# A change to a kernel

A Trainium2 kernel in raw Bass. Each change is traced through the code before it is run; then its result is given, and at the end why.

## The inputs

From the reference program:

~~~python
D_MODEL = 1024
BATCH = 1
SEQ = 1024
DEPTH = 2
GRID_W = 64
CTX_LEN = 256
HEAD_DIM = 64
EPS = 1e-6
NEG_INF = -1e30
A_HEADS = 8
A_KV_HEADS = 2
A_GROUP = A_HEADS // A_KV_HEADS
A_WINDOW = 128
A_BLOCK = 128
A_WIDTH = A_HEADS * HEAD_DIM
A_KV_WIDTH = A_KV_HEADS * HEAD_DIM
ROPE_BASE = 10000.0
B_GROUPS = 4
B_WIDTH = B_GROUPS * HEAD_DIM
CONV_W = 3
R_HEADS = 4
R_WIDTH = R_HEADS * HEAD_DIM
R_CHUNK = 128
F_GROUPS = 4
F_WIDTH = F_GROUPS * HEAD_DIM
N_BRANCH = 4
IN_NAMES = ("a_q", "a_k", "a_v", "a_z", "b_u", "b_b", "b_c", "b_z", "r_q", "r_k", "r_v", "r_z", "f_u", "f_z", "merge")
IN_SIZES = (A_WIDTH, A_KV_WIDTH, A_KV_WIDTH, A_WIDTH, B_WIDTH, B_WIDTH, B_WIDTH, B_WIDTH,
            R_WIDTH, R_WIDTH, R_WIDTH, R_WIDTH, F_WIDTH, F_WIDTH, N_BRANCH * D_MODEL)
IN_WIDTH = sum(IN_SIZES)
CTX_KV_NAMES = ("a_k", "a_v", "r_k", "r_v")
kernel_name = "hybrid_gated_branch_diffusion_trunk"
_drawn_inputs = setup_inputs
def setup_inputs(seed: int = 0) -> dict:
    key = jax.random.key(seed)
    ks = jax.random.split(key, 18)
    f32 = jnp.float32
    def nrm(k, shape, scale):
        return jax.random.normal(k, shape, f32) * scale
    decay_base = jnp.log(2.0 ** (5.0 + jnp.arange(R_HEADS, dtype=f32)) - 1.0)
    return {
        "x": nrm(ks[0], (BATCH, SEQ, D_MODEL), 1.0),
        "c": nrm(ks[1], (BATCH, D_MODEL), 1.0),
        "ctx": nrm(ks[2], (BATCH, CTX_LEN, D_MODEL), 1.0),
        "c_ctx": nrm(ks[3], (D_MODEL,), 1.0),
        "w_ada": nrm(ks[4], (DEPTH, D_MODEL, 3 * D_MODEL), 0.5 * D_MODEL ** -0.5),
        "b_ada": nrm(ks[5], (DEPTH, 3 * D_MODEL), 0.02),
        "norm_pre": 1.0 + nrm(ks[6], (DEPTH, D_MODEL), 0.05),
        "norm_post": 1.0 + nrm(ks[7], (DEPTH, D_MODEL), 0.05),
        "w_in": nrm(ks[8], (DEPTH, D_MODEL, IN_WIDTH), D_MODEL ** -0.5),
        "attn_sink": nrm(ks[9], (DEPTH, A_HEADS), 0.5),
        "conv_w": nrm(ks[10], (DEPTH, CONV_W, B_WIDTH), CONV_W ** -0.5),
        "conv_b": nrm(ks[11], (DEPTH, B_WIDTH), 0.02),
        "ret_decay": decay_base + nrm(ks[12], (DEPTH, 2, R_HEADS), 0.1),
        "w_o_attn": nrm(ks[13], (DEPTH, A_WIDTH, D_MODEL), A_WIDTH ** -0.5),
        "w_o_conv": nrm(ks[14], (DEPTH, B_WIDTH, D_MODEL), B_WIDTH ** -0.5),
        "w_o_ret": nrm(ks[15], (DEPTH, R_WIDTH, D_MODEL), R_WIDTH ** -0.5),
        "w_o_fourier": nrm(ks[16], (DEPTH, F_WIDTH, D_MODEL), F_WIDTH ** -0.5),
        "w_out": nrm(ks[17], (DEPTH, D_MODEL, D_MODEL), D_MODEL ** -0.5),
    }
def setup_inputs(seed=0):
    import zlib
    import numpy as np
    out = dict(_drawn_inputs(seed))
    spreads = {}
    factors = {'norm_post': 2.73, 'attn_sink': 8.0, 'conv_b': 8.0}
    for name, (base, spread) in spreads.items():
        noise = np.random.default_rng([zlib.crc32(name.encode()), seed]).standard_normal(out[name].shape)
        drawn = base * np.exp(spread * noise) if base else spread * noise
        out[name] = __import__('jax').numpy.asarray(drawn.astype(out[name].dtype))
    for name, factor in factors.items():
        out[name] = (out[name] * factor).astype(out[name].dtype)
    return out
~~~

## The kernel

This version passes the check below. Parts that the changes do not touch are left out, as marked.

~~~python
from contextlib import ExitStack
import concourse.bass as bass
from concourse import mybir
import numpy as np
F32 = mybir.dt.float32
F32R = mybir.dt.float32r
BF16 = mybir.dt.bfloat16
ALU = mybir.AluOpType
ACT = mybir.ActivationFunctionType
AX = mybir.AxisListType
P = 128
D = 1024
KT = D // P
SEQ = 1024
# ... lines 15 to 17 left out
HD = 64
# ... lines 19 to 21 left out
RH = 4
SCALE = HD ** -0.5
UNIT = 512
RING = 4
LOOK = 3
ADA_AHEAD = 5
SBUF_START = 16512
# ... lines 29 to 34 stand in the diff
        self.layer, self.ctx, self.full = layer, ctx, full
        self.s = 1 if ctx else 0
        self.T = CTX if ctx else SEQ
        self.BW = min(512, self.T)
        self.NB = self.T // self.BW
        self.NT = self.T // P
        self.TB = self.BW // P
class Count:
    def __init__(self, eng):
        self.eng, self.n, self.i, self.per = eng, {}, None, {}
    def now(self, name, more=0):
        v = self.n.get(name, 0) + more
        if self.i is not None and self.per.get(name):
            return self.i * self.per[name] + v
        return v
    def take(self, name, by=1):
        self.n[name] = self.n.get(name, 0) + by
        return self.now(name)
    def up(self, name, by=1):
        self.n[name] = self.n.get(name, 0) + by
        return by
    def skip(self, name, by):
        self.n[name] = self.n.get(name, 0) + by
    def loop(self, times, body, **per):
        before = dict(self.n)
# ... lines 60 to 104 left out
def trunk(nc, a, out):
    with ExitStack() as ctx:
# ... lines 107 to 110 left out
        hT = [at("hT_hi", [P, KT, SEQ], 0, F32R), at("hT_lo", [P, KT, SEQ], 8192, F32R)]
        Z = 16384
        z_pass = {0: at("z_x", [P, 2, ZT, 512], Z), 1: at("z_c", [P, 1, ZT, 256], Z)}
        RAW = Z + 2 * ZT * 512
        raw = at("w_raw", [P, RING, UNIT], RAW)
        w_hi = at("w_hi", [P, RING, UNIT], RAW + 2048, F32R)
        w_lo = at("w_lo", [P, RING, UNIT], RAW + 4096, F32R)
        W = RAW + 6144
# ... lines 119 to 178 left out
        rk = at("r_kT", [P, 2, SEQ], W + 4096)
        rv = at("r_v", [P, 8, 2, P], W + 6144)
        r_prev = at("r_prev", [P, 8, RH, HD], W + 8192)
        r_inc = at("r_inc", [P, 8, RH, HD], W + 10240)
        r_kz = at("r_kzeta", [P, 2, RH, 2, HD], W + 12288)
        xi = at("r_xi", [P, RH, P], W + 13312)
        dt_ = at("r_decay", [P, RH, P], W + 13824)
# ... lines 186 to 206 left out
        ps = ctx.enter_context(nc.psum_tensor("ps", [P, 8, 512], F32))
# ... lines 208 to 210 left out
        names = (
# ... lines 212 to 217 left out
            "proj_out", "raw_free", "v_turned",
            "score", "max_own", "max", "prob", "one_over", "prob_scaled", "probT", "probT_high", "probT_saved", "pv",
            "a_split_high", "a_split", "v_high", "q_high", "q_split", "out_low", "out_sum", "gated",
            "ret_exp", "ret_qx", "k_turned", "kz", "inc", "inc_saved", "sT", "sc", "ret_y", "ret_y_saved",
# ... lines 222 to 226 left out
        sem = {n: ctx.enter_context(nc.semaphore(n)) for n in names}
# ... lines 228 to 237 left out
        def pe_goes_on(eng, tally):
            eng.drain().then_inc(ended["pe"], tally.up("ended_pe"))
            tally.skip("ended_act", 1)
            tally.skip("ended_dve", 1)
        passes = []
        for layer in range(DEPTH):
            passes.append(Pass(layer, True, layer < DEPTH - 1))
# ... lines 245 to 251 stand in the diff
                    raw_no[n, t] = len(raw_no)
                if t in (A_V, R_V, R_V + 1):
                    turned_no[n, t] = len(turned_no)
            p.n = n
            p.units = 2 * len(p.tiles)
            p.stage = passes[n - 1].stage + passes[n - 1].stages if n else 1
            p.stages = 8 if p.full else 3
            if p.full:
                p.units += (2 if p.ctx else 16) + p.NB * (12 * KT + 2 * KT)
            units += p.units
        total_units = units
        def outside_in(p):
            return [c for k in range(p.NT // 2) for c in (k, p.NT - 1 - k)]
        def turned_at(n, count):
            first = 5 * 512 + 512 - P if n % 2 and count == 5 else (6 if n % 2 else 4) * 512
            return [((first + j * P) // 512, (first + j * P) % 512) for j in range(count)]
        def turned_view(n, count):
            first = turned_at(n, count)[0]
            start = (first[0] - 4) * 512 + first[1]
            return ps[:, 4:7, :].rearrange("p a n -> p (a n)")[:, start:start + count * P].rearrange(
                "p (j n) -> p j n", n=P)
        def results(p, b):
            if b < p.NB - 1:
                return y_first[:, :, 0:512], x_post_first[:, :, 0:512]
            return y_post[:, :, :], x_post[:, :, :]
        def token_tile(p, t):
# ... lines 278 to 283 stand in the diff
        def _(eng):
            tally = Count(eng)
# ... lines 286 to 300 left out
            def cols(w, k0, col, kk=4):
                return w[k0 * P:(k0 + kk) * P, bass.ds(eng.snap(col), P)].rearrange("(k p) n -> p k n", p=P)
            k4 = {"k": 4, "n": P}
            def tiles(l, first, count):
                w = a["w_in"][l]
                def body(i):
                    for t in range(2):
                        for u in range(2):
                            load(cols(w, 4 * u, i * (2 * P) + (first + t) * P), k4)
                rounds(count // 2, body, 4)
# ... lines 311 to 329 left out
            def merge(p, b):
                l = p.layer
                wo = ((a["w_o_attn"][l], 0), (a["w_o_rest"][l], 0), (a["w_o_rest"][l], 2), (a["w_o_rest"][l], 2))
                def body(i):
                    for j in range(4):
                        for u in range(2):
                            load(cols(a["w_in"][l], 4 * u, i * P + (MERGE + 8 * j) * P), k4)
                        load(cols(*wo[j], i * P), k4)
                rounds(KT, body, 12)
                for half in range(2):
                    for k in range(KT):
                        load(a["w_out"][l][k * P:(k + 1) * P, half * 512:(half + 1) * 512])
                        n = half * KT + k
                        if l + 1 < DEPTH and not p.ctx and b == p.NB - 1 and n % 3 == 2 and n // 3 < ADA_AHEAD:
                            if n // 3 == 0:
                                eng.wait_ge(sem["tot_done"], KT * sum(q.NB for q in passes[:p.n + 1] if q.full))
                                eng.wait_ge(sem["x_out"], 16 * (sum(q.NT for q in passes[:p.n + 1] if q.full) - p.TB))
                            ada(l + 1, n // 3)
            for p in passes:
                l = p.layer
                if not p.full:
                    tiles(l, A_K, 2)
                    modulation(p)
                    tiles(l, R_K, 4)
                    continue
                tiles(l, A_Q, 2)
# ... lines 356 to 364 stand in the diff
        def _(eng):
            tally = Count(eng)
            eng.sem_inc(sem["w_split"], tally.up("w_split", RING))
            def low(r):
                eng.wait_ge(sem["w_high"], tally.take("w_high"))
                eng.tensor_tensor(w_lo[:, r, :], raw[:, r, :], w_hi[:, r, :].bitcast(F32),
                                  ALU.subtract).then_inc(sem["w_split"], tally.up("w_split"))
            unit = [0]
            def low_parts(last):
                while unit[0] % RING and unit[0] < last:
                    low(unit[0] % RING)
                    unit[0] += 1
                rounds = (last - unit[0]) // RING
                def body(i):
                    for r in range(RING):
                        low(r)
                if rounds:
                    tally.loop(rounds, body, w_high=RING, w_split=RING)
                    unit[0] += RING * rounds
                while unit[0] < last:
                    low(unit[0] % RING)
                    unit[0] += 1
            def attention(p):
                groups = p.NT * 2
# ... lines 389 to 393 left out
                for n in range(p.NT * HEADS):
                    qb = n // HEADS
                    w = CTX + (0 if p.ctx else (3 - (qb == 0) - (qb == p.NT - 1)) * P)
# ... lines 397 to 400 left out
                        gated(n // 4 - 1)
                gated(groups - 1)
# ... lines 403 to 408 stand in the diff
            def norm(p):
                for b in range(p.NB):
                    for k in range(0, KT, 2):
                        eng.wait_ge(sem["hT_high"], tally.take("hT_high"))
                        c = slice(b * p.BW, (b + 1) * p.BW)
                        eng.tensor_tensor(hT[1][:, k, c], n_tmp[:, k % 4, 0:p.BW], hT[0][:, k, c].bitcast(F32),
                                          ALU.subtract).then_inc(sem["hT_low"], tally.up("hT_low"))
                        tally.skip("hT_high", 1)
            first = 0
            for p in passes:
                low_parts(first + LOOK)
                norm(p)
# ... lines 421 to 428 stand in the diff
        def _(eng):
            tally = Count(eng)
            eng.sem_inc(sem["w_used"], tally.up("w_used", RING))
            eng.sem_inc(sem["ret_y"], tally.up("ret_y", 2))
            tally.skip("w_split", RING)
            unit = [0]
            def mm(dst, lhsT, rhs, start, stop):
                return eng.matmul(dst, lhsT, rhs, start=start, stop=stop)
            def slot():
                eng.wait_ge(sem["w_split"], tally.take("w_split"))
                unit[0] += 1
                return (unit[0] - 1) % RING
            def three(dst, a_hi, a_lo, b_hi, b_lo, start, stop):
                mm(dst, a_hi, b_hi, start, False)
                mm(dst, a_hi, b_lo, False, False)
                return mm(dst, a_lo, b_hi, False, stop)
            def modulation(l):
# ... lines 446 to 449 left out
                for k in range(KT):
                    eng.wait_ge(ada_in[k], 16 * (l + 1))
                    for n in range(6):
                        ins = mm(ps[0:2, n, :], sT[:, :, k], w_ada[:, k, n * 512:(n + 1) * 512], k == 0, k == KT - 1)
# ... lines 454 to 468 left out
            def project(p, count, first=False, between=None):
                def body(i, first=False):
                    for t in range(2):
                        if between and t:
                            between()
                        eng.wait_ge(sem["proj_out"], tally.take("proj_out"))
                        for u in range(2):
                            r = slot()
                            for b in range(p.NB):
                                if first and t == 0:
                                    for name in ("hT_low", "hT_low_odd"):
                                        eng.wait_ge(sem[name], tally.now(name, KT // 2 * b + 2 * u + 2))
                                for k in range(4):
                                    kk, at_ = 4 * u + k, slice(b * p.BW, (b + 1) * p.BW)
                                    w = slice(k * P, (k + 1) * P)
                                    last = three(ps[:, 2 * t + b, 0:p.BW], w_hi[:, r, w], w_lo[:, r, w],
                                                 hT[0][:, kk, at_], hT[1][:, kk, at_], kk == 0, kk == KT - 1)
                            last.then_inc(sem["w_used"], tally.up("w_used"))
                if between:
                    body(0)
                    count -= 2
                if first:
                    body(0, True)
                    tally.skip("hT_low", KT // 2 * p.NB)
                    tally.skip("hT_low_odd", KT // 2 * p.NB)
# ... lines 494 to 499 stand in the diff
                    eng.wait_ge(sem["raw_free"], 2 + raw_no[p.n, before] + 1)
                src = buf[raw_no[p.n, t] % 2]
                for n in range(p.NT):
# ... lines 503 to 505 left out
            def attention(p):
                steps = [(qb, h) for qb in range(p.NT) for h in range(HEADS)]
                def window(qb):
                    if p.ctx:
                        return 0, 0
                    return max(qb - 1, 0), min(qb + 1, p.NT - 1) + 1
                def scores(n):
# ... lines 513 to 519 left out
                    if hi > lo:
                        L = (hi - lo) * P
                        parts = []
                        if lo < qb:
                            parts.append((512 - L, 0))
                        if hi - 1 > qb:
                            parts.append((512 - P, 1))
# ... lines 527 to 531 left out
                    mm(ps[:, c + 1, 0:CTX], q, kc[:, kv, 1, :], False, True).then_inc(sem["score"], tally.up("score"))
# ... lines 533 to 545 left out
                def values(n):
# ... lines 547 to 549 left out
                    if pair == 0:
                        if tally.now("out_sum"):
                            eng.wait_ge(sem["out_sum"], tally.now("out_sum"))
                        tally.skip("out_sum", 1)
                    dst, heads = ps[:, 7, pair * 2 * P:(pair + 1) * 2 * P], slice(2 * pair, 2 * pair + 2)
                    for j in range(count):
                        v = vx[:, lo + j, kv, :, :] if j < hi - lo else vc[:, j - (hi - lo), kv, :, :]
                        mm(dst, v, pT_hi[:, j, heads, :], j == 0, False)
                        last = mm(dst, v, pT_lo[:, j, heads, :], False, j == count - 1)
# ... lines 559 to 563 left out
                for n in range(len(steps) + 1):
# ... lines 565 to 568 left out
                    if n > 1 and n % 2 == 1:
                        eng.wait_ge(sem["probT_saved"], tally.now("probT_saved", 1))
# ... lines 571 to 607 stand in the diff
                        dst = ps[:, 2 + i % 2, h * HD:(h + 1) * HD]
                        v = rv[:, n, h // 2, h % 2 * HD:h % 2 * HD + HD]
                        mm(dst, r_sc[:, i % 2, h, :], v, True, False)
                        last = mm(dst, r_qx[:, i % 2, h, :], r_prev[:, n, h, :], False, True)
# ... lines 612 to 617 stand in the diff
                            for t in range(p.TB):
                                last = eng.transpose(ps[:, 4 + 2 * j + b, t * P:(t + 1) * P],
                                                     r_y[:, b * p.TB + t, 2 * j:2 * j + 2, :], ident[:, :])
                            last.then_inc(sem["ret_yT"], tally.up("ret_yT"))
                project(p, 2, between=turn_outputs)
            def fourier(p):
                eng.wait_ge(sem["proj_out"], 2 + tile_no[p.n, F_U + 1] + 1)
# ... lines 625 to 627 left out
                for n in range(p.NT):
                    eng.wait_ge(sem["four_done"], tally.take("four_done"))
                    for j in range(2):
                        u = f_u[:, j, n * P:(n + 1) * P] if p.ctx else f_fold[:, j, n // 4, n % 4 * P:(n % 4 + 1) * P]
                        last = mm(ps[:, 4 + n % 2, j * 256:(j + 1) * 256], u, f_bd[:, :], True, True)
                    last.then_inc(sem["four"], tally.up("four"))
                eng.wait_ge(sem["four_done"], tally.now("four_done", 2))
                parts = 1 if p.ctx else 2
                for part in range(parts):
                    for n in range(p.NT // parts):
                        for c in range(2):
                            if not p.ctx or c == 0:
                                r = slot()
                            w = slice(c * p.BW, (c + 1) * p.BW) if p.ctx else slice(0, 512)
                            m = p.NT // parts * part + n
# ... lines 643 to 646 left out
                            if not p.ctx or c == 1:
                                last.then_inc(sem["w_used"], tally.up("w_used"))
            def merge(p, b):
                at_ = slice(b * p.BW, (b + 1) * p.BW)
                if b:
                    eng.wait_ge(sem["y_out"], tally.now("y_out", 1 - p.TB))
                def body(i, first=False):
                    for j, (tile, count) in enumerate(BRANCH):
                        eng.wait_ge(sem["gate"], tally.take("gate"))
                        for u in range(2):
                            r = slot()
                            for k in range(4):
                                kk, w = 4 * u + k, slice(k * P, (k + 1) * P)
                                last = three(ps[:, j % 2, 0:p.BW], w_hi[:, r, w], w_lo[:, r, w],
                                             hT[0][:, kk, at_], hT[1][:, kk, at_], kk == 0, kk == KT - 1)
                            last.then_inc(sem["w_used"], tally.up("w_used"))
# ... lines 663 to 668 left out
                        for k in range(count):
                            kk = k + (2 if j == 3 else 0)
# ... lines 671 to 674 left out
                        last.then_inc(sem["w_used"], tally.up("w_used"))
                body(0, True)
                tally.loop(KT - 1, body, gate=4, w_split=12, w_used=12, opart_free=4)
                for half in range(2):
# ... lines 679 to 682 left out
                    for k in range(KT):
# ... lines 684 to 686 left out
                        for t in range(p.TB):
                            w = slice(t * P, (t + 1) * P)
                            last = three(ps[:, 4 - 4 * half + t, :], tot[0][:, k, w], tot[1][:, k, w],
                                         w_hi[:, r, :], w_lo[:, r, :], k == 0, k == KT - 1)
                        last.then_inc(sem["w_used"], tally.up("w_used"))
            stage_end(eng, tally, "pe")
            for p in passes:
# ... lines 694 to 698 left out
                if not p.full:
                    project(p, 2, True)
                    turn_values(p, A_V, None)
                    project(p, 4)
                    turn_values(p, R_V, A_V)
                    turn_values(p, R_V + 1, R_V)
                    stage_end(eng, tally, "pe")
                    states(p)
                    stage_end(eng, tally, "pe")
                    continue
                project(p, 6, True)
                turn_values(p, A_V, None)
                project(p, 4)
                stage_end(eng, tally, "pe")
                attention(p)
                pe_goes_on(eng, tally)
                eng.wait_ge(sem["prob"], tally.now("prob", 2))
# ... lines 716 to 731 stand in the diff
                    merge(p, b)
                if p.ctx:
# ... lines 734 to 740 left out
        def _(eng):
            tally = Count(eng)
            eng.sem_inc(sem["proj_out"], tally.up("proj_out", 2))
            eng.sem_inc(sem["prob"], tally.up("prob", 2))
            eng.sem_inc(sem["inc_saved"], tally.up("inc_saved", 2))
            eng.sem_inc(sem["ret_y_saved"], tally.up("ret_y_saved", 2))
            eng.sem_inc(sem["gate"], tally.up("gate", 2))
            tally.skip("hT_pre", 4)
            tally.skip("ret_y", 2)
            tally.skip("w_used__done", RING)
            split = [0]
            def act(dst, src, func=ACT.Copy, **kw):
                return eng.activation(dst, src, func, **kw)
            def split_high(count):
                for _ in range(count):
# ... lines 756 to 760 left out
                    eng.wait_ge(sem["w_used"], tally.take("w_used"))
                    act(w_hi[:, r, :], raw[:, r, :]).then_inc(sem["w_high"], tally.up("w_high"))
# ... lines 763 to 803 left out
            def root(p, b):
                at_ = slice(b * p.TB, (b + 1) * p.TB)
                eng.wait_ge(sem["mean"], tally.take("mean"))
                act(n_stat[:, 2, at_], n_stat[:, 1, at_], ACT.Sqrt).then_inc(sem["root"], tally.up("root"))
# ... lines 808 to 811 left out
            def norm(p):
                for b in range(p.NB):
                    for k in range(KT):
                        eng.wait_ge(sem["hT_pre"], tally.take("hT_pre"))
                        act(hT[0][:, k, b * p.BW:(b + 1) * p.BW], n_tmp[:, k % 4, 0:p.BW]).then_inc(sem["hT_high"], tally.up("hT_high"))
                        if b + 1 < p.NB and k % 2:
                            square(p, p.TB + k // 2)
                    if b + 1 < p.NB:
                        root(p, 1)
            def evacuate(p, t, dst, func=ACT.Copy):
                split_high(2)
                if dst is None:
                    eng.wait_ge(sem["raw_free"], tally.take("raw_free"))
                    dst = buf[raw_no[p.n, t] % 2][:, 0:p.T]
# ... lines 826 to 832 stand in the diff
                    eng.activation(vx[:, 4 * b:4 * b + 4, :, 0, :], ps[:, 4 + b, :].rearrange(
                        "p (t k d) -> p t k d", k=2, d=HD), ACT.Copy).then_inc(sem["v_high"], tally.up("v_high"))
            def tile_range(p, first, last):
                for t in range(first, last):
                    for z0, zt, count in ((A_Z, Z_A, 4), (B_Z, Z_B, 2), (R_Z, Z_R, 2), (F_Z, Z_F, 2)):
                        if z0 <= t < z0 + count:
                            evacuate(p, t, z_tile(p, zt + t - z0)[:, :, 0, :], ACT.Silu)
                            break
                    else:
                        dst = None
                        if B_U <= t < B_C:
                            dst = (c_u if t < B_B else c_b)[:, t % 2, 0:p.T]
                        elif F_U <= t:
                            dst = f_u[:, t - F_U, 0:p.T]
                        evacuate(p, t, dst)
            def attention(p):
                steps = [(qb, h) for qb in range(p.NT) for h in range(HEADS)]
                def width(qb):
                    return 0 if p.ctx else (3 - (qb == 0) - (qb == p.NT - 1)) * P
                def queries(m):
                    qb, kv = m // 2, m % 2
                    for hh in range(2):
                        rows, t = slice(hh * HD, hh * HD + HD), slice(2 * kv, 2 * kv + 2)
                        last = eng.activation(qs[rows, qb % 2, t, hh, :], qT[rows, t, qb * P:(qb + 1) * P], ACT.Copy)
# ... lines 857 to 875 left out
                def low_half():
# ... lines 877 to 879 left out
                    tally.skip("out_sum", 1)
# ... lines 881 to 900 left out
            def decay_tables():
                eng.wait_ge(sem["ret_in"], tally.now("ret_in"))
                for h in range(RH):
                    act(xi[:, h, :], r_tab[:, 4, :], ACT.Exp, scale=lgd[:, h:h + 1]).then_inc(sem["act_own"], tally.up("act_own"))
                for h in range(RH):
# ... lines 906 to 914 stand in the diff
                def squares(i):
                    eng.wait_ge(sem["ret_mean"], tally.take("ret_mean"))
                    for h in range(RH):
                        if tally.now("ret_square"):
                            eng.wait_ge(sem["ret_square"], tally.now("ret_square"))
                        act(r_sq[:, :], r_y[:, order[i], h, :], ACT.Square,
                            accum_out=r_stat[:, 3, order[i] * RH + h:order[i] * RH + h + 1]).then_inc(
                                sem["ret_square"], tally.up("ret_square"))
                for i, n in enumerate(order):
                    eng.wait_ge(sem["ret_y"], tally.take("ret_y"))
                    for h in range(RH):
                        ins = act(r_y[:, n, h, :], ps[:, 2 + i % 2, h * HD:(h + 1) * HD],
                                  accum_out=r_stat[:, 0, n * RH + h:n * RH + h + 1])
                        ins.then_inc(sem["ret_y_saved"], tally.up("ret_y_saved")) if h == RH - 1 else ins.then_inc(
                            sem["act_own"], tally.up("act_own"))
                    if i > 1:
# ... lines 931 to 936 stand in the diff
            def fourier(p):
                for n in range(p.NT):
# ... lines 939 to 941 left out
                tally.skip("w_used__done", 2 if p.ctx else 16)
            def gated_high(p, b):
                for tile, count in BRANCH:
                    src = z_pass[p.s][:, b, tile:tile + count, :]
                    act(yT[1][0][:, tile:tile + count, 0:p.BW], src).then_inc(sem["y_hi"], tally.up("y_hi"))
            def sources(p, b):
                src = (a["ctx"][0] if p.ctx else a["x"][0]) if p.layer == 0 else (c_mid if p.ctx else x_mid)
                dst = (out[0] if p.layer == DEPTH - 1 else x_mid) if not p.ctx else c_mid
                rows = slice(b * p.BW, (b + 1) * p.BW)
                return [m[rows, :].rearrange("(t p) n -> p t n", p=P) for m in (src, dst)]
# ... lines 952 to 956 left out
            def merge(p, b):
# ... lines 958 to 963 left out
                def body(i, first=False):
                    for j in range(4):
# ... lines 966 to 968 left out
                        eng.wait_ge(sem["w_used"], tally.take("w_used__done", 2))
                        eng.wait_ge(sem["opart_free"], tally.take("opart_free"))
                        act(tmp[:, j % 2, 0:p.BW], ps[:, j % 2, 0:p.BW], ACT.Sigmoid).then_inc(sem["gate"], tally.up("gate"))
# ... lines 972 to 976 left out
                def out_squares(half):
                    eng.wait_ge(sem["w_used"], tally.take("w_used__done", 8))
# ... lines 979 to 1000 left out
            for p in passes:
# ... lines 1002 to 1007 left out
                if not p.full:
                    after = passes[p.n + 1]
                    tokens(after, 0)
                    for n, t in enumerate(p.tiles):
                        tile_range(p, t, t + 1)
# ... lines 1013 to 1016 left out
                    states(p)
# ... lines 1018 to 1021 left out
                tile_range(p, A_Q, A_Z)
                if not p.ctx:
                    values_high(p)
                tile_range(p, A_Z, B_U)
# ... lines 1026 to 1029 left out
                tile_range(p, B_U, B_B)
                decay_tables()
                tile_range(p, B_B, R_Q)
# ... lines 1033 to 1045 stand in the diff
                    merge(p, b)
                if p.ctx:
                    squares(passes[p.n + 1], 0)
                send(p, p.NB - 1)
# ... lines 1050 to 1052 left out
        def _(eng):
# ... lines 1054 to 1059 left out
            tally.skip("w_used__done", RING)
            tally.skip("prob", 2)
            tally.skip("gate", 2)
            tally.skip("inc_saved", 2)
            tally.skip("ret_y_saved", 2)
# ... lines 1065 to 1116 left out
            def scaled(p, b):
                at_ = slice(b * p.TB, (b + 1) * p.TB)
                eng.wait_ge(sem["square"], tally.take("square", p.TB))
                eng.tensor_scalar(n_stat[:, 1, at_], n_stat[:, 0, at_], 1.0 / D, EPS, ALU.mult, ALU.add).then_inc(sem["mean"], tally.up("mean"))
                eng.wait_ge(sem["root"], tally.take("root"))
                eng.reciprocal(n_stat[:, 0, at_], n_stat[:, 2, at_]).then_inc(sem["dve_own"], tally.up("dve_own"))
# ... lines 1123 to 1125 left out
            def norm(p):
                for b in range(p.NB):
                    c = slice(b * p.BW, (b + 1) * p.BW)
                    def low(k):
                        eng.wait_ge(sem["hT_high"], tally.take("hT_high", 2))
                        tt(hT[1][:, k, c], n_tmp[:, k % 4, 0:p.BW], hT[0][:, k, c].bitcast(F32), ALU.subtract).then_inc(sem["hT_low_odd"], tally.up("hT_low_odd"))
# ... lines 1132 to 1145 left out
            def placed(p, t):
                eng.wait_ge(sem["proj_out"], 2 + tile_no[p.n, t] + 1)
# ... lines 1148 to 1170 left out
            def a_keys(p):
# ... lines 1172 to 1190 left out
                for b in range(p.NB):
                    eng.wait_ge(sem["v_high"], tally.take("v_high"))
                    at_ = slice(4 * b, 4 * b + 4)
                    name = "raw_free" if b == p.NB - 1 else "dve_own"
                    tt(vx[:, at_, :, 1, :], ps[:, 4 + b, :].rearrange("p (t k d) -> p t k d", k=2, d=HD),
                       vx[:, at_, :, 0, :].bitcast(F32), ALU.subtract).then_inc(sem[name], tally.up(name))
# ... lines 1197 to 1201 left out
            def attention(p):
# ... lines 1203 to 1205 left out
                def queries(m):
                    qb, kv = m // 2, m % 2
                    eng.wait_ge(sem["q_high"], tally.take("q_high"))
                    for hh in range(2):
                        rows, t = slice(hh * HD, hh * HD + HD), slice(2 * kv, 2 * kv + 2)
# ... lines 1211 to 1242 left out
                def add_halves(g):
# ... lines 1244 to 1246 left out
                    for half in range(2):
                        rows = slice(half * HD, half * HD + HD)
# ... lines 1249 to 1281 left out
            def convolution(p):
# ... lines 1283 to 1299 left out
                for j in range(2):
                    placed(p, B_Z + j)
                    zz = z_tile(p, Z_B + j)[:, :, 0, :]
                    tt(zz, zz, c_y[:, j, 0:p.T].rearrange("p (b n) -> p b n", b=p.NB)).then_inc(sem["dve_own"], tally.up("dve_own"))
            def decay_tables():
# ... lines 1305 to 1309 left out
                tt(dt_[:, :, :], r_e[:, :, 0, :], r_e[:, :, 1, :], ALU.add).then_inc(sem["dve_own"], tally.up("dve_own"))
            def scan(p, d, s):
                rows = slice(d * HD, (d + 1) * HD)
                order = list(range(p.NT))[::-1] if d else list(range(p.NT))
                new = r_prev[rows, order[s + 1], :, :] if s + 1 < p.NT else state_c[rows, :, :]
                for h in range(RH):
                    eng.scalar_tensor_tensor(new[:, h, :], r_prev[rows, order[s], h, :], gch[rows, h:h + 1],
                                             r_inc[rows, order[s], h, :], ALU.mult, ALU.add).then_inc(
                                                 sem["dve_own"], tally.up("dve_own"))
            def states(p):
                for d in range(2):
                    rows = slice(d * HD, (d + 1) * HD)
                    dst = r_prev[rows, d * (p.NT - 1), :, :]
                    (eng.memset(dst, 0.0) if p.ctx else eng.tensor_copy(dst, state_c[rows, :, :])).then_inc(sem["dve_own"], tally.up("dve_own"))
                def taken(i):
                    eng.wait_ge(sem["inc_saved"], tally.take("inc_saved"))
                    eng.wait_ge(sem["dve_own"], tally.now("dve_own"))
# ... lines 1327 to 1333 stand in the diff
                    if i > 1:
                        taken(i - 2)
                for i in range(p.NT - 2, p.NT):
                    taken(i)
            def last_states(p, i):
                s = p.NT // 2 + i
                if s < (p.NT if p.ctx else p.NT - 1):
# ... lines 1341 to 1343 left out
            def retention(p):
                order = outside_in(p)[::-1]
                def center(i):
                    n = order[i]
                    m = slice(n * RH, (n + 1) * RH)
# ... lines 1349 to 1353 left out
                for i, n in enumerate(order):
                    eng.wait_ge(sem["sT"], tally.take("sT"))
                    if i > 1:
# ... lines 1357 to 1363 stand in the diff
                    if i > 1:
                        center(i - 2)
                for i in range(p.NT - 2, p.NT):
                    center(i)
                tally.skip("ret_y", 2)
                m = p.NT * RH
# ... lines 1370 to 1375 left out
                for b in range(p.NB):
                    g, c = slice(b * p.TB * RH, (b + 1) * p.TB * RH), slice(b * p.TB, (b + 1) * p.TB)
                    y = r_y[:, c, :, :].rearrange("p c h d -> p (c h) d")
                    tt(y, y, r_stat[:, 0, g].unsqueeze(2).to_broadcast([P, p.TB * RH, HD])).then_inc(sem["ret_norm"], tally.up("ret_norm"))
                def fold(j):
                    if not p.ctx:
                        placed(p, F_U + j)
                        first, second = f_u[:, j, 0:512], f_u[:, j, 512:1024]
# ... lines 1384 to 1389 stand in the diff
                        zz = z_pass[p.s][:, b, Z_R + j, :]
                        tt(zz, ps[:, 4 + 2 * j + b, 0:p.BW], zz).then_inc(sem["ret_done"], tally.up("ret_done"))
                fold(1)
            def fourier(p):
                for n in range(p.NT):
                    eng.wait_ge(sem["four_hi"], tally.take("four_hi"))
# ... lines 1396 to 1402 stand in the diff
                        if not p.ctx:
                            places = places[:, :, part::2]
# ... lines 1405 to 1411 stand in the diff
                    tt(yT[1][1][:, tile:tile + count, 0:p.BW], z_pass[p.s][:, b, tile:tile + count, :],
                            yT[1][0][:, tile:tile + count, 0:p.BW].bitcast(F32), ALU.subtract).then_inc(sem["y_split"], tally.up("y_split"))
            def merge(p, b):
                tmp = tmp_blk[b]
                eng.wait_ge(sem["y_split"], tally.now("y_split"))
                acc = tmp[:, 2, 0:p.BW]
                def body(i):
                    for j in range(4):
                        eng.wait_ge(sem["gate"], tally.take("gate"))
                        eng.wait_ge(sem["w_used"], tally.take("w_used__done", 3))
                        g, o = tmp[:, j % 2, 0:p.BW], ps[:, 2 + j % 2, 0:p.BW]
# ... lines 1423 to 1425 left out
                        else:
                            t = tmp[:, 3, 0:p.BW]
# ... lines 1428 to 1431 left out
                    eng.tensor_copy(tot[0][:, bass.ds(i, 1), 0:p.BW], acc.unsqueeze(1)).then_inc(sem["dve_own"], tally.up("dve_own"))
                    eng.wait_ge(sem["dve_own"], tally.now("dve_own"))
                    tt(tot[1][:, bass.ds(i, 1), 0:p.BW], acc.unsqueeze(1),
                            tot[0][:, bass.ds(i, 1), 0:p.BW].bitcast(F32), ALU.subtract).then_inc(sem["tot_done"], tally.up("tot_done"))
                    eng.wait_ge(sem["tot_done"], tally.now("tot_done"))
                tally.loop(KT, body, gate=4, w_used__done=12, opart_free=4, dve_own=4, tot_done=1)
# ... lines 1438 to 1441 left out
                for half in range(2):
                    eng.wait_ge(sem["w_used"], tally.take("w_used__done", KT))
# ... lines 1444 to 1455 left out
                for t in range(p.TB):
                    at_ = slice(2 * t, 2 * t + 2)
                    eng.scalar_tensor_tensor(x[:, at_, :], y[:, at_, :], stat[:, 1, t:t + 1], x[:, at_, :], ALU.mult, ALU.add).then_inc(sem["x_new"], tally.up("x_new"))
            constants()
            stage_end(eng, tally, "dve")
            for p in passes:
# ... lines 1462 to 1465 left out
                if not p.full:
# ... lines 1467 to 1469 left out
                    tally.skip("w_used__done", 2 * len(p.tiles))
                    stage_end(eng, tally, "dve")
                    states(p)
# ... lines 1473 to 1488 left out
                for j in range(2):
                    to(p, R_Q + j, halves(qd[:, 2 * j, 0:p.T], qd[:, 2 * j + 1, 0:p.T]))
                r_keys(p)
                stage_end(eng, tally, "dve")
                states(p)
# ... lines 1494 to 1500 stand in the diff
                    merge(p, b)
                if p.ctx:
# ... lines 1503 to 1524 left out
~~~

## The check

Each version is built for the chip and then run in the instruction-level simulator with its race detector on. The run must end, and the outputs must be finite and agree with the reference within bounds. A version can fail by a data race, a semaphore race, a deadlock, NaN or inf, wrong values, a read of memory that it has not written, or a refusal by the build. The simulator fills memory that was never written with NaN and refuses most reads of bytes that still belong to an earlier tile.

## Change 1, to the kernel above

~~~diff
--- before.py
+++ after.py
@@ -29,6 +29,7 @@
 A_Q, A_K, A_V, A_Z, B_U, B_B, B_C, B_Z, R_Q, R_K, R_V, R_Z, F_U, F_Z, MERGE = (
     0, 4, 5, 6, 10, 12, 14, 16, 18, 20, 22, 24, 26, 28, 30)
 Z_A, Z_B, Z_R, Z_F, ZT = 0, 4, 6, 8, 10
+FILL = (R_Z, R_Z + 1, F_Z, F_Z + 1)
 BRANCH = ((Z_A, 4), (Z_B, 2), (Z_R, 2), (Z_F, 2))
 class Pass:
     def __init__(self, layer, ctx, full):
@@ -245,7 +246,7 @@
             passes.append(Pass(layer, False, True))
         units, tile_no, raw_no, turned_no = 0, {}, {}, {}
         for n, p in enumerate(passes):
-            p.tiles = list(range(MERGE)) if p.full else [A_K, A_V, R_K, R_K + 1, R_V, R_V + 1]
+            p.tiles = [*range(R_Z), *FILL, F_U, F_U + 1] if p.full else [A_K, A_V, R_K, R_K + 1, R_V, R_V + 1]
             for t in p.tiles:
                 tile_no[n, t] = len(tile_no)
                 if t < A_Z or B_C <= t < B_Z or R_Q <= t < R_Z:
@@ -278,6 +279,8 @@
             return x_first[:, t, :] if not p.ctx and t < p.TB else x_tile[:, t % p.TB, :]
         def z_tile(p, tile, count=1):
             return z_pass[p.s][:, 0:p.NB, tile:tile + count, :]
+        def fill_bank(p, t):
+            return 6 - 2 * (tile_no[p.n, t] % 2)
         def banks(first, p):
             return ps[:, first:first + p.NB, 0:p.BW]
         @block.sync
@@ -356,9 +359,9 @@
                 if p.ctx:
                     modulation(p)
                 tiles(l, A_Q + 2, F_U - 2)
+                tiles(l, F_Z, 2)
                 tiles(l, F_U, 2)
                 fourier(p)
-                tiles(l, F_Z, 2)
                 for b in range(p.NB):
                     merge(p, b)
         @block.gpsimd
@@ -403,6 +406,8 @@
             def retention(p):
                 eng.wait_ge(ended["dve"], p.stage + 5)
                 for i, n in enumerate(outside_in(p)[::-1]):
+                    if i == 2:
+                        low_parts(first + 2 * R_Z + 6 + LOOK)
                     eng.wait_ge(sem["ret_y"], tally.take("ret_y"))
                     eng.tensor_tensor(r_qx[:, i % 2, :, :], qd[:, :, n * P:(n + 1) * P], xi[:, :, :],
                                       ALU.mult).then_inc(sem["ret_qx"], tally.up("ret_qx"))
@@ -421,8 +426,9 @@
                 if p.full:
                     low_parts(first + 2 * B_U + LOOK)
                     attention(p)
-                    low_parts(first + 2 * F_U + LOOK)
+                    low_parts(first + 2 * R_Z + 4 + LOOK)
                     retention(p)
+                    low_parts(first + 2 * R_Z + 6 + LOOK)
                 first += p.units
             low_parts(total_units)
         @block.tensor
@@ -494,6 +500,24 @@
                     count -= 2
                 if count:
                     tally.loop(count // 2, body, proj_out=2, w_split=4, w_used=4)
+            def filler(p):
+                for t in FILL:
+                    eng.wait_ge(sem["proj_out"], tally.take("proj_out"))
+                    for u in range(2):
+                        r = slot()
+                        for b in range(p.NB):
+                            at_ = slice(b * p.BW, (b + 1) * p.BW)
+                            for k in range(4):
+                                kk, w = 4 * u + k, slice(k * P, (k + 1) * P)
+                                last = three(ps[:, fill_bank(p, t) + b, 0:p.BW], w_hi[:, r, w], w_lo[:, r, w],
+                                             hT[0][:, kk, at_], hT[1][:, kk, at_], kk == 0, kk == KT - 1)
+                                if k == 3 and b == p.NB - 1:
+                                    last.then_inc(sem["w_used"], tally.up("w_used"))
+                                if k % 2:
+                                    yield
+            def fill_in(fill, parts):
+                for _ in range(parts):
+                    next(fill, None)
             def turn_values(p, t, before):
                 eng.wait_ge(sem["proj_out"], 2 + tile_no[p.n, t] + 1)
                 if before is not None:
@@ -571,37 +595,41 @@
                         values(n - 2)
                 eng.wait_ge(sem["probT_saved"], tally.now("probT_saved", 2))
                 values(len(steps) - 1)
-            def states(p):
+            def states(p, fill=None):
                 order = outside_in(p)
                 def turn_keys(i):
                     for j in range(2):
-                        last = eng.transpose(ps[:, 4 + i % 2, j * P:(j + 1) * P],
+                        last = eng.transpose(ps[:, i % 2, j * P:(j + 1) * P],
                                              rk[:, j, order[i] * P:(order[i] + 1) * P], ident[:, :])
                     last.then_inc(sem["k_turned"], tally.up("k_turned"))
                 turn_keys(0)
                 for i, n in enumerate(order):
                     if i + 1 < p.NT:
                         turn_keys(i + 1)
+                    if fill:
+                        fill_in(fill, 8 * p.NB // p.NT)
                     eng.wait_ge(sem["kz"], tally.take("kz"))
                     eng.wait_ge(sem["inc_saved"], tally.take("inc_saved"))
                     for h in range(RH):
                         v = rv[:, n, h // 2, h % 2 * HD:h % 2 * HD + HD]
-                        last = mm(ps[:, 6 + i % 2, h * HD:(h + 1) * HD], r_kz[:, i % 2, h, :, :], v, True, True)
+                        last = mm(ps[:, 2 + i % 2, h * HD:(h + 1) * HD], r_kz[:, i % 2, h, :, :], v, True, True)
                     last.then_inc(sem["inc"], tally.up("inc"))
-            def retention(p):
+                eng.wait_ge(sem["inc_saved"], tally.now("inc_saved", 2))
+            def retention(p, fill):
                 order = outside_in(p)[::-1]
                 def scores(i):
                     c = slice(order[i] * P, (order[i] + 1) * P)
                     for h in range(RH):
                         rows = slice(h % 2 * HD, h % 2 * HD + HD)
-                        last = mm(ps[:, i % 2 + 4 * (h % 2), h // 2 * P:(h // 2 + 1) * P], rk[rows, h // 2, c],
+                        last = mm(ps[:, h % 2, h // 2 * P:(h // 2 + 1) * P], rk[rows, h // 2, c],
                                   qd[rows, h, c], True, True)
                     last.then_inc(sem["sT"], tally.up("sT"))
                 scores(0)
                 for i, n in enumerate(order):
+                    eng.wait_ge(sem["sc"], tally.take("sc"))
                     if i + 1 < p.NT:
                         scores(i + 1)
-                    eng.wait_ge(sem["sc"], tally.take("sc"))
+                    fill_in(fill, 4 * p.NB // p.NT)
                     eng.wait_ge(sem["ret_qx"], tally.take("ret_qx"))
                     eng.wait_ge(sem["ret_y_saved"], tally.take("ret_y_saved"))
                     for h in range(RH):
@@ -612,6 +640,7 @@
                     last.then_inc(sem["ret_y"], tally.up("ret_y"))
                 eng.wait_ge(sem["ret_y_saved"], tally.now("ret_y_saved", 2))
                 def turn_outputs():
+                    eng.wait_ge(sem["proj_out"], 2 + tile_no[p.n, F_Z + 1] + 1)
                     for b in range(p.NB):
                         eng.wait_ge(sem["ret_norm"], tally.take("ret_norm"))
                         for j in range(2):
@@ -716,16 +745,17 @@
                 project(p, 8)
                 pe_goes_on(eng, tally)
                 project(p, 6)
+                fill = filler(p)
+                fill_in(fill, 2 * p.NB)
                 turn_values(p, R_V, A_V)
+                fill_in(fill, 2 * p.NB)
                 turn_values(p, R_V + 1, R_V)
-                project(p, 2)
                 stage_end(eng, tally, "pe")
-                states(p)
-                retention(p)
+                states(p, fill)
+                retention(p, fill)
                 pe_goes_on(eng, tally)
                 eng.wait_ge(sem["ret_done"], tally.take("ret_done", 2 * p.NB))
                 fourier(p)
-                project(p, 2)
                 pe_goes_on(eng, tally)
                 eng.wait_ge(sem["proj_out"], tally.now("proj_out", 2))
                 for b in range(p.NB):
@@ -826,7 +856,7 @@
                 if len(dst.shape) == 2:
                     dst = dst.rearrange("p (b n) -> p b n", b=p.NB)
                 eng.wait_ge(sem["w_used"], tally.take("w_used__done", 2))
-                act(dst, banks(2 * (tile_no[p.n, t] % 2), p), func).then_inc(sem["proj_out"], tally.up("proj_out"))
+                act(dst, banks(fill_bank(p, t) if t in FILL else 2 * (tile_no[p.n, t] % 2), p), func).then_inc(sem["proj_out"], tally.up("proj_out"))
             def values_high(p):
                 eng.wait_ge(sem["v_turned"], turned_no[p.n, A_V] + 1)
                 for b in range(p.NB):
@@ -906,9 +936,15 @@
                     act(r_e[:, h, 0, :], r_tab[:, 0, :], ACT.Exp, scale=lg[:, h:h + 1]).then_inc(sem["act_own"], tally.up("act_own"))
                     act(r_e[:, h, 1, :], r_tab[:, 2, :], ACT.Exp, scale=lg[:, RH + h:RH + h + 1]).then_inc(sem["ret_exp"], tally.up("ret_exp"))
             def states(p):
+                if p.full:
+                    tile_range(p, FILL[0], FILL[0] + 1)
                 for i, n in enumerate(outside_in(p)):
                     eng.wait_ge(sem["inc"], tally.take("inc"))
-                    act(r_inc[:, n, :, :], ps[:, 6 + i % 2, 0:RH * HD].rearrange("p (h d) -> p h d", h=RH)).then_inc(sem["inc_saved"], tally.up("inc_saved"))
+                    act(r_inc[:, n, :, :], ps[:, 2 + i % 2, 0:RH * HD].rearrange("p (h d) -> p h d", h=RH)).then_inc(sem["inc_saved"], tally.up("inc_saved"))
+                    if p.full and i == p.NT // 2 - 1:
+                        tile_range(p, FILL[1], FILL[1] + 1)
+                if p.full:
+                    tile_range(p, FILL[2], FILL[2] + 1)
             def retention(p):
                 order = outside_in(p)[::-1]
                 eng.dma_start(f_bd[:, :], a["dft_head"][p.s].rearrange("p c n -> p (c n)")).then_inc(sem["head_in"], tally.up("head_in", 16))
@@ -931,6 +967,7 @@
                         squares(i - 2)
                 for i in range(p.NT - 2, p.NT):
                     squares(i)
+                tile_range(p, FILL[3], FILL[3] + 1)
                 eng.wait_ge(sem["ret_var"], tally.take("ret_var"))
                 act(r_stat[:, 2, 0:p.NT * RH], r_stat[:, 1, 0:p.NT * RH], ACT.Sqrt).then_inc(sem["ret_root"], tally.up("ret_root"))
                 tile_range(p, F_U, F_Z)
@@ -1033,13 +1070,12 @@
                 stage_end(eng, tally, "act")
                 if not p.ctx:
                     eng.dma_start(rope[:, :, :], a["rope"]).then_inc(sem["rope_in"], tally.up("rope_in", 16))
-                tile_range(p, R_Q, F_U)
+                tile_range(p, R_Q, R_Z)
                 stage_end(eng, tally, "act")
                 states(p)
                 retention(p)
                 stage_end(eng, tally, "act")
                 fourier(p)
-                tile_range(p, F_Z, MERGE)
                 stage_end(eng, tally, "act")
                 gated_high(p, 0)
                 for b in range(p.NB):
@@ -1327,7 +1363,7 @@
                     scan(p, i % 2, i // 2)
                 for i in range(p.NT):
                     eng.wait_ge(sem["k_turned"], tally.take("k_turned"))
-                    k = ps[:, 4 + i % 2, 0:RH * HD].rearrange("p (h d) -> p h d", h=RH)
+                    k = ps[:, i % 2, 0:RH * HD].rearrange("p (h d) -> p h d", h=RH)
                     for d in range(2):
                         ins = tt(r_kz[:, i % 2, :, d, :], k, zeta[:, d, :].unsqueeze(2).to_broadcast([P, RH, HD]))
                         ins.then_inc(sem["kz"], tally.up("kz")) if d else ins.then_inc(sem["dve_own"], tally.up("dve_own"))
@@ -1357,7 +1393,7 @@
                         eng.wait_ge(sem["ret_y"], tally.take("ret_y"))
                     for h in range(2):
                         ins = tt(r_sc[:, i % 2, h::2, :],
-                                 ps[:, i % 2 + 4 * h, 0:2 * P].rearrange("p (j n) -> p j n", j=2), dt_[:, h::2, :])
+                                 ps[:, h, 0:2 * P].rearrange("p (j n) -> p j n", j=2), dt_[:, h::2, :])
                         ins.then_inc(sem["sc"], tally.up("sc")) if h else ins.then_inc(sem["dve_own"], tally.up("dve_own"))
                     if i % 2 == 0:
                         last_states(p, i // 2)
@@ -1384,6 +1420,7 @@
                         tt(f_fold[:, j, 0, :], first, second, ALU.add).then_inc(sem["dve_own"], tally.up("dve_own"))
                         tt(f_fold[:, j, 1, :], first, second, ALU.subtract).then_inc(sem["folded"], tally.up("folded"))
                 fold(0)
+                placed(p, R_Z + 1)
                 for b in range(p.NB):
                     for j in range(2):
                         eng.wait_ge(sem["ret_yT"], tally.take("ret_yT"))
@@ -1396,7 +1433,7 @@
                     tt(f_ab[1][:, n, :, :, :].rearrange("p j c n -> p (j c n)"), ps[:, 4 + n % 2, :],
                             f_ab[0][:, n, :, :, :].bitcast(F32).rearrange("p j c n -> p (j c n)"), ALU.subtract).then_inc(sem["four_done"], tally.up("four_done"))
                 placed(p, F_Z + 1)
-                eng.wait_ge(sem["w_used"], tally.now("w_used__done", units_of(p)[0]))
+                eng.wait_ge(sem["w_used"], tally.now("w_used__done", units_of(p)))
                 for part in range(1 if p.ctx else 2):
                     for j in range(2):
                         places = z_tile(p, Z_F + j)[:, :, 0, :]
@@ -1405,7 +1442,7 @@
                         tt(places, ps[:, 4 + 2 * part + j, 0:p.BW].rearrange("p (b n) -> p b n", b=p.NB),
                            places).then_inc(sem["dve_own"], tally.up("dve_own"))
             def units_of(p):
-                return 2 * F_Z + (2 if p.ctx else 16), 2 * MERGE + (2 if p.ctx else 16)
+                return 2 * MERGE + (2 if p.ctx else 16)
             def gated_low(p, b):
                 for tile, count in BRANCH:
                     eng.wait_ge(sem["y_hi"], tally.take("y_hi"))
@@ -1494,7 +1531,7 @@
                 retention(p)
                 stage_end(eng, tally, "dve")
                 fourier(p)
-                tally.skip("w_used__done", units_of(p)[1])
+                tally.skip("w_used__done", units_of(p))
                 stage_end(eng, tally, "dve")
                 gated_low(p, 0)
                 for b in range(p.NB):
~~~

### Trace

1. Hunks in order.
- `FILL = (R_Z, R_Z+1, F_Z, F_Z+1)` = 24, 25, 28, 29.
- `p.tiles` for full passes becomes 0..23, 24, 25, 28, 29, 26, 27, which alters `tile_no`.
- `fill_bank` gives PSUM 6 or 4.
- Sync loads F_Z before F_U.
- GpSimd `low_parts` targets change, one of them inside retention at `i == 2`.
- PE gets a generator `filler` and `fill_in`.
- `states` moves key turns to banks 0/1 and increments to 2/3, with a closing `inc_saved` wait.
- `retention` scores move to banks 0/1 single-buffered, with `sc` waited earlier.
- `turn_outputs` gains a `proj_out` wait.
- PE main order drops two `project(p, 2)`.
- ACT `evacuate` picks `fill_bank`. The four FILL evacuations move into states and retention.
- DVE reads follow the new banks, `placed(p, R_Z + 1)` is added, and `units_of` becomes one number.

2. Numbering. The passes are ctx full, x full, ctx short, x full, with tile bases 0, 30, 60, 66, all even. R_Z sits at position 24 (bank 6), R_Z+1 at 25 (bank 4), F_Z at 26 (6), F_Z+1 at 27 (4), F_U at 28, F_U+1 at 29. For F_U the PE writes `2 * t + b` = 0 and 2, and ACT reads `2 * (tile_no % 2)` = 0 and 2. These agree. With NB = 2 the fill pairs are 6,7 and 4,5. R_V and R_V+1 are not in FILL, so the short pass is untouched by the choice.

3. Do loads match consumption? Sync: tiles 0,1; `tiles(l, A_Q + 2, F_U - 2)` loads 24 tiles, 2..25; then 28,29; then 26,27; then fourier. PE: 6+4+8+6 = 24 tiles, filler 24, 25, 28, 29, `project(p, 2, between=...)` 26, 27, fourier. The same sequence. Per-pass unit totals are unchanged.

4. Is the generator emptied exactly? Each tile yields 2·NB·2 = 4·NB times, so 16·NB in all. Before states: 2NB + 2NB, all of R_Z. States: `8 * p.NB // p.NT` is 2 for x over 8 trips (16 = 8·NB) and 4 for ctx over 2 trips (8). Retention: 1 over 8, or 2 over 2, giving 4·NB. The sum is 16·NB. The last `w_used` increment stands before the last yield, so nothing is stranded.

5. Does the unit ring deadlock? Units are counted within a pass; R_Z uses 48,49, R_Z+1 50,51, F_Z 52,53, F_Z+1 54,55, F_U 56,57. `split_high(2)` precedes each evacuation, and LOOK is 3 (the initial split is left out, but the GpSimd targets imply it). After tile 23 ACT has split 51 units, 0..50, so PE has 48 and 49 before `stage_end`.
x pass: ACT FILL[0] splits 51,52, needing units 47,48 used. PE trips 0-1 use unit 50, trips 2-3 unit 51. ACT's FILL[1] follows increment 3: it splits 53,54 (49,50 used) and reads R_Z+1 once 51 is used, which PE issues before increment 3. Trips 6-7 need unit 53, already split. FILL[2] follows increment 7, needing 51, 52 for splitting and 53 for reading; all are issued.
ctx pass: FILL[1] follows trip 0, where `NT // 2 - 1` = 0 and PE has finished unit 51. Trip 1 uses 52 and 53. No cycle.

6. GpSimd: is its low half late? Before retention it reaches 55 units (0..54), fed by FILL[1] mid-states. PE retention trips 0-3 in x use unit 54. Units 55,56 come from FILL[2]; GpSimd does them at `i == 2`, before waiting for `ret_y`, and PE needs 55 only at trip 4. In ctx `i == 2` never comes. PE trip 1 wants unit 55, and GpSimd's trips 0 and 1 wait for `ret_y` 1 and 2, both met by the initial 2, so it runs on to the following `low_parts`. That closes the ctx case.

7. Retention tail. PE F_U unit 57 needs FILL[3]'s split, after all squares. Those need every `ret_y`, already issued by PE, and DVE means. `turn_outputs` waits for F_Z+1's evacuation, which needs unit 55 used. ACT then waits `ret_var`, which depends on squares, not on turned outputs. DVE in x holds in `fold(0)` for F_U, which PE computes before `between()`. All these advance.

8. Key and increment banks. Banks 0..3 held tiles 22 and 23, evacuated by ACT ahead of its `stage_end`; PE's `stage_end` precedes states (its body is left out; taken as the barrier its name says). `turn_keys(i+1)` reuses bank (i+1)%2 after PE has taken `kz` of i-1. Increments at i use bank 2+i%2 after `inc_saved` of i-2 thanks to the initial 2. The added `tally.now("inc_saved", 2)` is 2 plus all takes: every increment has been read before retention's y writes in banks 2,3.

9. Scores in banks 0,1. Could `scores(i+1)` overwrite banks DVE still reads? PE first takes `sc`, raised by the h = 1 read; the h = 0 read is earlier on the same DVE queue. The Trainium skill says the queue is strict FIFO and, on VectorE, that the next op starts only after the pipe empties, apart from the not-held case, which it warns makes a following op start earlier. Here the start quadrants are all 0, so the second read could in principle overlap the first; but both stream in queue order through one datapath, so the second's completion lies after the first's reads. Row tiles: even heads use rows 0-63 and bank 0, odd heads rows 64-127 and bank 1. The Trainium skill, on PSUM, forbids different row tiles in one bank; each bank has one. Heads 0 and 2 share bank 0 with single start/stop matmuls, so cleared bits cost no data.

10. Fill banks against other users. R_Z in 6,7 is written while `turn_values` runs. Its destination lines are left out; `values_high` and its low half read `4 + b` for A_V, and the wait for the previous tile's `raw_free` is what a single buffer at 4,5 needs. Attention's last bank 7 readers: R_Z waits for tile 22's evacuation, which follows ACT's `stage_end` after convolution. R_Z+1 in 4,5 follows PE's `stage_end`, by which DVE has emptied R_V+1. F_Z takes 6 after `proj_out` shows R_Z out; F_Z+1 takes 4 after R_Z+1. `take` gives tile m the wait "tiles through m-2 evacuated", matching the parity. Outputs turned into 4..7 wait for `tile_no[p.n, F_Z + 1] + 1`. No two engines meet in a bank. Accumulation pairs stay in banks no other `start` touches while open.

11. Consumers of z. R_Z+1: `placed(p, R_Z + 1)` precedes the multiply, which ctx needs since its fold does not wait. F_Z: `placed(p, F_Z + 1)` stands in DVE fourier. The z slots 8 and 9 are written earlier than before; whether some left-out tensor overlaps them in retention cannot be seen.

12. DVE's fourier wait: `units_of` = 60 + 16 or 60 + 2, which is exactly tiles plus DFT units, now that F_Z precedes fourier; the later skip is the same number. ACT's `w_used__done` takes 2 per tile for 30 tiles and then skips 16 or 2, in PE order. The removed `project(p, 2)` after fourier leaves merge writing banks 0..3 while DVE may read 4..7; merge's bank 4 use needs `tot_done`, which DVE raises after its fourier reads.

13. Legality: the moved operands keep engine, memory and shape; `fill_bank` is in scope for PE and ACT.

14. Weighing: no certain fault in the printed lines. The riskiest new access is filler writing 4..7 beside turned values and turned outputs; the `proj_out` waits and the `stage_end` close what is visible, with the turn destinations and z aliasing unseen. The forecast is a pass.

Verdict before the run: it passes the check (chance of passing: 82 in 100).

### Result

The version passed the check. It also gave the right result on a Trainium2 chip.

## Why change 1 passed

A near version deadlocked:

~~~text
DeadlockException: Deadlock detected!
simulate(): machine quiescent with 32 timeline(s) still parked — deadlock:
  core 0 I-11759: parked on SemWait { wait: SyncWait { sync_type: semaphore, id: 159, ant_name: Some("inc"), wait_mode: sem_ge_imm, wait_value: Some(1), wait_reg: None }, receive_overhead_ns: 8 }
  core 0 I-1460: parked on SemWait { wait: SyncWait { sync_type: semaphore, id: 102, ant_name: Some("w_high"), wait_mode: sem_ge_imm, wait_value: Some(54), wait_reg: None }, receive_overhead_ns: 35 }
[cut]
~~~

From that version to this one:

~~~diff
--- before.py
+++ after.py
@@ -608,5 +608,5 @@
                         turn_keys(i + 1)
                     if fill:
-                        fill_in(fill, 8 * p.NB * 2 // p.NT)
+                        fill_in(fill, 8 * p.NB // p.NT)
                     eng.wait_ge(sem["kz"], tally.take("kz"))
                     eng.wait_ge(sem["inc_saved"], tally.take("inc_saved"))
@@ -630,5 +630,5 @@
                     if i + 1 < p.NT:
                         scores(i + 1)
-                    fill_in(fill, 4 * p.NB * 2 // p.NT)
+                    fill_in(fill, 4 * p.NB // p.NT)
                     eng.wait_ge(sem["ret_qx"], tally.take("ret_qx"))
                     eng.wait_ge(sem["ret_y_saved"], tally.take("ret_y_saved"))
~~~

The place most easily broken is how much filler PE issues per `states` trip, because ACT splits units 53 and 54 only after it has taken an increment. In the first (ctx) pass NB = 1 and NT = 2.

Before `states`, R_Z takes 4 parts (units 48, 49). `fill_in(fill, 8 * p.NB // p.NT)` then gives 4 parts per trip, exactly R_Z+1 (units 50, 51). PE issues the first `inc`, and ACT goes on to FILL[1], whose `split_high(2)` makes units 53 and 54. Trip 1 may then use 52 and 53.

With `8 * p.NB * 2 // p.NT` trip 0 runs 8 parts, so F_Z's units 52 and 53 come before that `inc`. After FILL[0] ACT has split only through 52, and it waits for `inc`. The message shows the ring: one instruction is parked on `inc` at 1 and another on `w_high` at 54, unit 53 being the 54th. That second wait matches GpSimd's `low`. PE's own wait, likely on `w_split` for unit 53, is in the cut part. The deciding rule is the code's order of waits: nothing PE issues before an increment may need a unit that ACT splits after it.

The doubled retention count was not reached in that run.

The trace in hindsight. Step 5 decided it: for ctx it puts FILL[1] after trip 0, when "PE has finished unit 51", and leaves 52 and 53 to trip 1. Step 4 supplies the 4 parts per trip. Recounting both gives the same numbers. No step on which the pass rests proved false. Step 11 overstates one wait: ctx does not need `placed(p, R_Z + 1)`, because DVE's `ret_yT` wait already follows PE's wait in `turn_outputs` for F_Z+1's evacuation, which ACT does after R_Z+1's.

Some closings leaned on left-out lines: `stage_end` in steps 8 and 10, the `turn_values` destinations in step 10, possible aliasing of the z slots in step 11, and the `tot_done` wait before merge's bank 4 in step 12. The simulator pass settles those for the simulator: no race or wrong value was reported. The separate chip run gave the right result, but it does not prove each order, including the VectorE overlap weighed in step 9.

To carry over. When matmuls are spread as filler between other work, count for each pass shape the last weight unit the filler needs before each increment, and check that the engine refilling the ring splits that unit without first waiting for that increment.
